# A change to a kernel

A Trainium2 kernel in raw Bass. Each change is traced through the code before it is run; then its result is given, and at the end why.

## The inputs

From the reference program:

~~~python
D_MODEL = 1024
BATCH = 1
SEQ = 256
DEPTH = 2
GRID_W = 64
CTX_LEN = 256
HEAD_DIM = 64
ROPE_PAIRS_PER_AXIS = HEAD_DIM // 4
ROPE_THETA = 10000.0
EPS = 1e-6
Q_BLOCK = 128
NA_HEADS = 8
WIN_ROWS = 8
WIN_COLS = 16
GQA_HEADS = 8
GQA_KV_HEADS = 2
NA_W = NA_HEADS * HEAD_DIM
GQA_Q_W = GQA_HEADS * HEAD_DIM
GQA_KV_W = GQA_KV_HEADS * HEAD_DIM
AB_SPLITS = [NA_W, 2 * NA_W, 3 * NA_W, 3 * NA_W + GQA_Q_W, 3 * NA_W + GQA_Q_W + GQA_KV_W]
AB_IN = 3 * NA_W + GQA_Q_W + 2 * GQA_KV_W
AB_OUT = NA_W + GQA_Q_W
DIFF_HEADS = D_MODEL // (2 * HEAD_DIM)
DIFF_W = DIFF_HEADS * 2 * HEAD_DIM
DIFF_IN = 3 * DIFF_W
N_EXPERTS = 64
TOP_K = 8
D_EXPERT = D_MODEL // 4
ROUTED_SCALE = 2.5
MOE_BLOCK = 128
N_EVEN = (DEPTH + 1) // 2
N_ODD = DEPTH // 2
kernel_name = 'hybrid_na_gqa_diffattn_moe_dit'
_drawn_inputs = setup_inputs
def setup_inputs(seed: int = 0) -> dict:
    key = jax.random.key(seed)
    keys = jax.random.split(key, 29)
    D, E, F = D_MODEL, N_EXPERTS, D_EXPERT
    def normal(i, shape, scale):
        return jax.random.normal(keys[i], shape, jnp.float32) * scale
    def gain(i, shape):
        return 1.0 + normal(i, shape, 0.05)
    return {
        'x': normal(0, (BATCH, SEQ, D), 1.0),
        'c': normal(1, (BATCH, D), 1.0),
        'ctx': normal(2, (BATCH, CTX_LEN, D), 1.0),
        'c_ctx': normal(3, (D,), 1.0),
        'ada_w': normal(4, (DEPTH, D, 6 * D), 0.5 * D ** -0.5),
        'ada_b': normal(5, (DEPTH, 6 * D), 0.02),
        'norm_mix': gain(6, (DEPTH, D)),
        'norm_ffn': gain(7, (DEPTH, D)),
        'ab_w_in': normal(8, (N_EVEN, D, AB_IN), D ** -0.5),
        'ab_w_out': normal(9, (N_EVEN, AB_OUT, D), AB_OUT ** -0.5),
        'na_rpb': normal(10, (N_EVEN, NA_HEADS, 2 * WIN_ROWS - 1, 2 * WIN_COLS - 1), 0.05),
        'gqa_q_gain': gain(11, (N_EVEN, HEAD_DIM)),
        'gqa_k_gain': gain(12, (N_EVEN, HEAD_DIM)),
        'diff_w_in': normal(13, (N_ODD, D, DIFF_IN), D ** -0.5),
        'diff_w_out': normal(14, (N_ODD, DIFF_W, D), DIFF_W ** -0.5),
        'diff_lq1': normal(15, (N_ODD, HEAD_DIM), 0.1),
        'diff_lk1': normal(16, (N_ODD, HEAD_DIM), 0.1),
        'diff_lq2': normal(17, (N_ODD, HEAD_DIM), 0.1),
        'diff_lk2': normal(18, (N_ODD, HEAD_DIM), 0.1),
        'diff_sub_gain': gain(19, (N_ODD, 2 * HEAD_DIM)),
        'router_w': normal(20, (DEPTH, D, E), D ** -0.5),
        'router_bias': normal(21, (DEPTH, E), 0.01),
        'expert_w_gate': normal(22, (DEPTH, E, D, F), D ** -0.5),
        'expert_w_up': normal(23, (DEPTH, E, D, F), D ** -0.5),
        'expert_w_down': normal(24, (DEPTH, E, F, D), F ** -0.5),
        'shared_w_gate': normal(25, (DEPTH, D, F), D ** -0.5),
        'shared_w_up': normal(26, (DEPTH, D, F), D ** -0.5),
        'shared_w_down': normal(27, (DEPTH, F, D), F ** -0.5),
        'final_norm': gain(28, (D,)),
    }
def setup_inputs(seed=0):
    import zlib
    import numpy as np
    out = dict(_drawn_inputs(seed))
    spreads = {}
    factors = {'na_rpb': 8.0,
     'gqa_q_gain': 5.254,
     'gqa_k_gain': 6.732,
     'diff_lk1': 2.781,
     'diff_lk2': 3.674,
     'diff_sub_gain': 3.006}
    for name, (base, spread) in spreads.items():
        noise = np.random.default_rng([zlib.crc32(name.encode()), seed]).standard_normal(out[name].shape)
        drawn = base * np.exp(spread * noise) if base else spread * noise
        out[name] = jnp.asarray(drawn.astype(out[name].dtype))
    for name, factor in factors.items():
        out[name] = (out[name] * factor).astype(out[name].dtype)
    return out
~~~

## The kernel

This version passes the check below. Parts that the changes do not touch are left out, as marked.

~~~python
from contextlib import ExitStack
import numpy as np
import concourse.bass as bass
from concourse import mybir
F32 = mybir.dt.float32
BF16 = mybir.dt.bfloat16
I32 = mybir.dt.int32
ALU = mybir.AluOpType
ACT = mybir.ActivationFunctionType
AX = mybir.AxisListType.X
P = 128
D = 1024
KD = D // P
# ... lines 14 to 17 left out
WIN_ROWS = 8
HEAD = 64
# ... lines 20 to 23 left out
DIFF_HEADS = 8
# ... lines 25 to 31 left out
LAM_INIT = 0.8 - 0.6 * float(np.exp(-0.3))
STREAMS = 2
TILES = (CTX + LAT) // P
SLOTS = 128
BIG = 16384
MASKED = -1e30
NA_ROWS = LAT // GRID_W
REL = NA_ROWS + 2
# ... lines 40 to 46 stand in the diff
    _at += _n
CONST_W = _at
def later_first(*lists):
    tagged = sorted(((i + 0.5) / len(l), n, g) for n, l in enumerate(lists) for i, g in enumerate(l))
# ... lines 51 to 55 left out
BATCH = 4
class Plan:
    def __init__(self, caps, rings, groups):
        self.caps = caps
        self.gu_ring, self.d_ring = rings
        units = [(rank, b) for group in groups for rank in group for b in range(caps[rank])]
        assert sorted(set(rank for rank, _ in units)) == list(range(E)) and len(units) == sum(caps)
        self.R = (len(units) + UNITS - 1) // UNITS
        self.U = self.R * UNITS
        self.units = units + [(-1, 0)] * (self.U - len(units))
        self.batches = (self.R + BATCH - 1) // BATCH
        self.seq, self.first_round, self.last_round = [], {}, {}
        for u, (rank, _) in enumerate(self.units):
            if rank >= 0:
                if rank not in self.first_round:
                    self.first_round[rank] = u // UNITS
                    self.seq.append(rank)
                self.last_round[rank] = u // UNITS
        self.at = {rank: q for q, rank in enumerate(self.seq)}
        for ring in rings:
            for q in range(ring, E):
                assert self.last_round[self.seq[q - ring]] < self.first_round[self.seq[q]]
        self.W = self.U + E
    def tiles(self, n):
        ranks = []
        for rank, _ in self.units[n * UNITS:(n + 1) * UNITS]:
# ... lines 82 to 89 left out
    def last(self, q):
# ... lines 91 to 99 left out
    def places(self):
        places, at = {}, 0
# ... lines 102 to 114 left out
def plan_of_512():
    caps = (6, 5) + (4,) * 7 + (3,) * 23 + (2,) * 31 + (1,)
    fours, threes, twos, one = range(2, 9), list(range(9, 32)), list(range(32, 63)), 63
    large = [(0, twos.pop(0)), (1, threes.pop(0))]
    trios = [(threes.pop(0), threes.pop(0), twos.pop(0)) for _ in range(11)]
    pairs = [(twos.pop(0), twos.pop(0)) for _ in range(9)]
# ... lines 121 to 123 left out
def plan_of_256():
    caps = (5,) * 2 + (4,) * 3 + (3,) * 5 + (2,) * 20 + (1,) * 34
    threes, twos, ones = list(range(5, 10)), list(range(10, 30)), list(range(30, 64))
# ... lines 127 to 129 left out
    pairs = [(twos.pop(0), twos.pop(0)) for _ in range(2)]
# ... lines 131 to 136 left out
def constants():
    c = np.zeros((P, PLAN_AT[-1]), np.float32)
    def put(name, a):
        c[:, CONST[name][0]:CONST[name][1]] = a
    p = np.arange(P)
    put("ident", np.eye(P))
    flip = np.zeros((P, P))
    for half in range(2):
        for i in range(GRID_W):
            flip[half * GRID_W + i, half * GRID_W + GRID_W - 1 - i] = 1.0
    put("flip", flip)
    put("before", p[:, None] < p[None, :])
    put("ones", np.ones((P, P)))
    put("iota", np.tile(np.arange(512), (P, 1)))
    pick = np.zeros((P, 2))
# ... lines 152 to 157 stand in the diff
    inside = (key[None] >= start[:, None]) & (key[None] < start[:, None] + WIN_COLS)
    put("na_mask", np.where(inside, 0.0, MASKED))
    t = np.arange(LAT)
    pairs = HEAD // 4
    freq = (np.float32(10000.0) ** (-np.arange(pairs, dtype=np.float32) / np.float32(pairs))).astype(np.float32)
    row, column = (t // GRID_W).astype(np.float32), (t % GRID_W).astype(np.float32)
    angle = np.concatenate([row[:, None] * freq, column[:, None] * freq], axis=-1).astype(np.float32)
    put("cos", np.cos(angle).reshape(2, P, ROPE).transpose(1, 0, 2).reshape(P, -1))
    put("sin", np.sin(angle).reshape(2, P, ROPE).transpose(1, 0, 2).reshape(P, -1))
    put("tok_hi", np.tile(P * np.arange(TILES) - BIG, (P, 1)))
    put("tok_lo", p[:, None])
    for i, plan in enumerate(PLANS):
        c[:, PLAN_AT[i]:PLAN_AT[i + 1]] = plan.array()
    return c
class Stage:
    def __init__(self, core, name):
        self.core, self.nc, self.name, self.sems = core, core.nc, name, []
        self.stack, self.sem_stack = ExitStack(), ExitStack()
        self.left_sems, self.left_stack = core.left
        self.cleared = not self.left_sems
    def __enter__(self):
        return self
    def sb(self, name, shape, dt=F32):
        return self.stack.enter_context(self.nc.sbuf_tensor(f"{self.name}_{name}", shape, dt))
    def sem(self, name):
        s = self.sem_stack.enter_context(self.nc.semaphore(f"{self.name}_{name}"))
        self.sems.append(s)
        return s
# ... lines 186 to 197 left out
class Chain:
    def __init__(self, eng, sem):
        self.eng, self.sem, self.n = eng, sem, 0
    def __call__(self, ins):
        self.n += 1
        ins.then_inc(self.sem, 1)
        self.eng.wait_ge(self.sem, self.n)
BLOCK = 512
STREAM = 4
AB_FIRST = 3
class Stream:
    def __init__(self, nc, wb, a):
        self.nc, self.wb, self.fed = nc, wb, 0
        self.loaded = [nc.alloc_semaphore(f"block_loaded{i}") for i in range(STREAM)]
        self.blocks, self.start, self.end = [], {}, {}
        ada = a["ada_w"].rearrange("l (p k) n -> l p k n", k=KD)
        for name, src in (("ada_first", ada[0][:, :, 0:2 * D]), ("ab_w_in", a["ab_w_in"][:, :, AB_FIRST * BLOCK:].rearrange("o (k p) n -> p (o k) n", p=P)),
                          ("ab_w_in_rest", a["ab_w_in"][:, :, 0:AB_FIRST * BLOCK].rearrange("o (k p) n -> p (o k) n", p=P)),
                          ("ada_rest", ada[0][:, :, 2 * D:]), ("ada1", ada[1]), ("ab_w_out", a["ab_w_out"].rearrange("o (k p) n -> p (o k) n", p=P)),
                          ("diff_w_kv", a["diff_w_in"][:, :, D:].rearrange("o (k p) n -> p (o k) n", p=P)),
                          ("diff_w_q", a["diff_w_in"][:, :, 0:D].rearrange("o (k p) n -> p (o k) n", p=P)),
                          ("diff_w_out", a["diff_w_out"].rearrange("o (k p) n -> p (o k) n", p=P))):
            self.start[name] = len(self.blocks)
            width = src.shape[-1]
            for c in range(0, width, BLOCK):
                self.blocks.append(src[:, :, c:min(c + BLOCK, width)])
            self.end[name] = len(self.blocks)
    def feed(self, sp, upto, first, used=None):
        for n in range(self.fed, upto):
            if n - STREAM >= first:
                sp.wait_ge(*used(n - STREAM - first))
            src = self.blocks[n]
            sp.dma_start(self.at(n)[:, :, 0:src.shape[-1]], src).then_inc(self.loaded[n % STREAM], 16)
        self.fed = max(self.fed, upto)
    def at(self, n):
        return self.wb[:, n % STREAM, :].rearrange("p (k n) -> p k n", n=BLOCK)
    def take(self, pe, n):
        pe.wait_ge(self.loaded[n % STREAM], 16 * (n // STREAM + 1))
        return self.at(n)
class Core:
    def __init__(self, nc, ctx, a):
        def sb(name, shape, dt=F32):
            return ctx.enter_context(nc.sbuf_tensor(name, shape, dt))
        self.nc = nc
        self.left = [], ExitStack()
        self.x = sb("x_res", [P, TILES, D])
        self.const = sb("const", [P, CONST_W])
        self.cols = sb("cols", [P, P])
        self.mod = sb("mod", [P, 2, 6 * KD, STREAMS])
        self.amp = sb("amp", [P, 2, 2, STREAMS, KD])
        self.hT = sb("hT", [P, KD, TILES * P])
        self.silu = sb("silu", [P, KD, 32])
        self.wb = sb("wb", [P, STREAM, KD * BLOCK])
        self.pool = sb("pool", [P, 5, 2 * D])
        self.stream = Stream(nc, self.wb, a)
        self.ps = ctx.enter_context(nc.psum_tensor("ps", [P, 8, 512], F32))
        self.xn = self.piece(0, 2)
    def c(self, name):
        return self.const[:, CONST[name][0]:CONST[name][1]]
# ... lines 257 to 259 left out
    def gate_column(self, layer, which, stream, k):
        return self.mod[:, layer, (2 + 3 * which) * KD + k, stream:stream + 1]
    def shift_column(self, layer, which, stream, k):
        return self.mod[:, layer, 3 * which * KD + k, stream:stream + 1]
class Modulation:
    def __init__(self, core, st, jobs, first, sum_banks, col_banks):
        self.core, self.jobs, self.first = core, jobs, first
        self.sum_banks, self.col_banks = sum_banks, col_banks
        self.part = st.sb("part", [P, 2, BLOCK])
        self.sums_ready, self.part_ready = st.sem("sums_ready"), st.sem("part_ready")
        self.colsum_ready, self.col_done = st.sem("colsum_ready"), st.sem("col_done")
    def used(self, n):
        return self.sums_ready, n + 1
    def pe_sums(self, pe, n):
        core, nc = self.core, self.core.nc
# ... lines 275 to 282 stand in the diff
            mm = nc.tensor.matmul(core.ps[g:g + 32, bank, :], core.silu[:, k, :], w[:, k, :], start=k < 4,
                                  stop=k >= 4, skip_group_check=True, tile_position=(0, g))
        mm.then_inc(self.sums_ready, 1)
    def pe_columns(self, pe, n):
        core, nc = self.core, self.core.nc
        pe.wait_ge(self.part_ready, n + 1)
        if n >= len(self.col_banks):
            pe.wait_ge(self.col_done, n - len(self.col_banks) + 1)
        bank = self.col_banks[n % len(self.col_banks)]
        for j in range(4):
            mm = nc.tensor.matmul(core.ps[:, bank, 2 * j:2 * j + 2], self.part[:, n % 2, j * P:(j + 1) * P],
                                  core.c("pick"), start=True, stop=True)
        mm.then_inc(self.colsum_ready, 1)
    def dve_part(self, dve, n):
        dve.wait_ge(self.sums_ready, n + 1)
        if n >= 2:
            dve.wait_ge(self.colsum_ready, n - 1)
        bank = self.sum_banks[n % len(self.sum_banks)]
        self.core.nc.vector.tensor_copy(self.part[:, n % 2, :], self.core.ps[:, bank, :]).then_inc(self.part_ready, 1)
    def dve_take(self, dve, n):
        dve.wait_ge(self.colsum_ready, n + 1)
        layer, block = self.jobs[n]
        out = self.core.mod[:, layer].rearrange("p j s -> p (j s)")[:, 8 * block:8 * block + 8]
# ... lines 306 to 329 stand in the diff
        self.ss, self.rs = st.sb("ss", [P, TILES]), st.sb("rs", [P, 3, TILES])
        self.sq_ready, self.var_ready, self.root_ready = st.sem("sq"), st.sem("var"), st.sem("root")
        self.row_ready, self.inverse = st.sem("row"), st.sem("inverse")
    def act_square(self, act, i):
# ... lines 334 to 349 left out
MOD_BLOCKS = 6 * D // BLOCK
MOD_FIRST = 2 * D // BLOCK
def modulation(core, a):
    nc = core.nc
    with Stage(core, "adaln") as st:
        rows = st.sb("rows", [P, P])
        cond = st.sb("cond", [P, STREAMS, KD])
        tmp = st.sb("tmp", [P, 2, STREAMS * KD])
        const_in, rows_in, cond_in = (st.sem(n) for n in ("const_in", "rows_in", "cond_in"))
        x_in = [st.sem(f"x_in{s}") for s in range(STREAMS)]
# ... lines 360 to 362 left out
        with nc.Block() as block:
            @block.sync
            def _(sp):
# ... lines 366 to 373 left out
                sp.dma_start(rows[0:nb, :], a["ada_b"].rearrange("l (j p) -> (l j) p", p=P)).then_inc(rows_in, 16)
                sp.dma_start(rows[nb:nb + 16, :], a["norm_mix"].rearrange("l (j p) -> (l j) p", p=P)).then_inc(rows_in, 16)
                sp.dma_start(rows[nb + 16:nb + 32, :], a["norm_ffn"].rearrange("l (j p) -> (l j) p", p=P)).then_inc(rows_in, 16)
# ... lines 377 to 388 left out
            def _(pe):
# ... lines 390 to 397 left out
                pe.wait_ge(rows_in, 48)
                nc.tensor.transpose(core.ps[:, 6, 0:P], rows[:], core.c("ident")).then_inc(rowsT, 1)
# ... lines 400 to 419 left out
def norm_transpose(core, layer, which, streams, sync=None):
    nc = core.nc
    name = f"norm{layer}{which}"
    with Stage(core, name) as st:
        xn = core.xn
        turned, taken = st.sem("turned"), [st.sem("taken_dve"), st.sem("taken_act")]
# ... lines 426 to 430 left out
        with nc.Block() as block:
# ... lines 432 to 437 left out
            def _(act):
                for n in range(1, len(items), 2):
                    act.wait_ge(turned, n + 1)
                    out, src, amp, shift = scaled(n)
                    nc.scalar.activation(out, src, ACT.Identity, scale=amp, bias=shift).then_inc(taken[1], 1)
            @block.tensor
            def _(pe):
                for n, (i, s, k) in enumerate(items):
# ... lines 446 to 450 left out
                    mm.then_inc(turned, 1)
            @block.vector
            def _(dve):
                for n in range(0, len(items), 2):
                    dve.wait_ge(turned, n + 1)
                    out, src, amp, shift = scaled(n)
                    nc.vector.tensor_scalar(out, src, amp, shift, ALU.mult, ALU.add).then_inc(taken[0], 1)
# ... lines 458 to 469 left out
class QKNorm:
    ITEMS = [("q", c) for c in range(4)] + [("k", g) for g in range(GQA_KV)]
    def __init__(self, core, st, a, w):
        self.core, self.a, self.w = core, a, w
        self.gain = st.sb("gain", [P, 2, HEAD])
        self.sq = st.sb("sq", [P, TILES, GQA_HEADS * HEAD])
        self.ss = st.sb("ss", [P, 4, TILES * GQA_HEADS])
        self.sk = st.sb("sk", [P, 4, TILES * GQA_KV])
        self.tmp = st.sb("tmp", [P, 4, GQA_HEADS * ROPE])
        self.kdup = st.sb("kdup", [P, TILES, GQA_KV, 2, HEAD])
        self.gains_in, self.own = st.sem("gains_in"), st.sem("own")
        self.var_ready, self.root_ready = st.sem("var_ready"), st.sem("root_ready")
        self.qk_ready, self.turned = st.sem("qk_ready"), st.sem("turned")
        self.taken = [st.sem("taken_dve"), st.sem("taken_act")]
    def load(self, sp):
        sp.dma_start(self.gain[:, 0, :], self.a["gqa_q_gain"].to_broadcast([P, HEAD])).then_inc(self.gains_in, 16)
        sp.dma_start(self.gain[:, 1, :], self.a["gqa_k_gain"].to_broadcast([P, HEAD])).then_inc(self.gains_in, 16)
# ... lines 487 to 494 left out
    def act_take(self, act):
        for n in range(1, len(self.ITEMS), 2):
            act.wait_ge(self.turned, n + 1)
            self.core.nc.scalar.copy(*self.place(n)).then_inc(self.taken[1], 1)
    def dve_take(self, dve):
        for n in range(0, len(self.ITEMS), 2):
            dve.wait_ge(self.turned, n + 1)
            self.core.nc.vector.tensor_copy(*self.place(n)).then_inc(self.taken[0], 1)
    def dve_norm(self, dve):
        core, nc = self.core, self.core.nc
        gain, sq, ss, sk, tmp, kdup = self.gain, self.sq, self.ss, self.sk, self.tmp, self.kdup
        q, k = self.w.qb, self.w.kvb[:, :, 0:GQA_KV * HEAD]
        link = Chain(dve, self.own)
# ... lines 508 to 538 left out
    def pe_turn(self, pe):
        nc = self.core.nc
        pe.wait_ge(self.qk_ready, 1)
        for n, (kind, c) in enumerate(self.ITEMS):
            for t in range(TILES):
                src = self.w.qb[:, t, c * P:(c + 1) * P] if kind == "q" else \
                    self.kdup[:, t, c].rearrange("p u d -> p (u d)")
                mm = nc.tensor.transpose(self.core.ps[:, n, t * P:(t + 1) * P], src, self.core.c("ident"))
            mm.then_inc(self.turned, 1)
def project_even(core, a, w):
    nc = core.nc
    widths = [BLOCK] * 4 + [2 * GQA_KV * HEAD]
    rows = 2 * WIN_ROWS - 1
    first = core.stream.start["ab_w_in"]
    with Stage(core, "proj0") as st:
# ... lines 554 to 556 left out
        blocks = [3, 4, 0, 1, 2]
# ... lines 558 to 617 left out
def attend_even(core, w):
    nc = core.nc
    with Stage(core, "attn0") as st:
# ... lines 621 to 624 left out
        scored, max_ready, exp_ready, recip_ready = (
            st.sem(n) for n in ("scored", "max_ready", "exp_ready", "recip_ready"))
        norm_pool, norm_act = st.sem("norm_pool"), st.sem("norm_act")
        turned, pT_ready, summed, out_done = st.sem("turned"), st.sem("pT_ready"), st.sem("summed"), st.sem("out_done")
# ... lines 629 to 638 stand in the diff
            else:
                eng.wait_ge(norm_pool, n - (n + 1) // 3 + 1)
        def keys(s):
            return CTX if s == 0 else CTX + LAT
# ... lines 643 to 653 left out
        with nc.Block() as block:
# ... lines 655 to 659 left out
            def _(pe):
                def score(m):
# ... lines 662 to 665 left out
                    for e in range(2):
# ... lines 667 to 669 left out
                        mm = nc.tensor.matmul(core.ps[:, 2 * (m % 2) + e, 0:keys(s)], qT[base:base + HEAD, t * P:(t + 1) * P],
                                              kT[base:base + HEAD, 0:keys(s)], start=True, stop=not local,
                                              skip_group_check=True)
                        if not local:
                            mm.then_inc(scored, 1)
                    for e in range(2):
                        h = items[2 * m + e][0]
                        if h < NA_HEADS and s == 1:
                            bias = w.bias[:, h, 2 - 2 * i:2 - 2 * i + NA_ROWS, :].rearrange("p u c -> p (u c)")
                            nc.tensor.matmul(core.ps[:, 2 * (m % 2) + e, CTX:CTX + LAT], core.c("flip"), bias, start=False,
                                             stop=True, skip_group_check=True).then_inc(scored, 1)
                def turn(n):
# ... lines 682 to 684 left out
                    for kt in range(keys(items[n][1]) // P):
                        mm = nc.tensor.transpose(core.ps[:, 4 + n % 2, kt * P:(kt + 1) * P],
                                                 pn[:, n % 4, kt * P:(kt + 1) * P], core.c("ident"))
                    mm.then_inc(turned, 1)
                def weigh(g):
# ... lines 690 to 693 left out
                    for kt in range(keys(s) // P):
                        for e in range(2):
                            h = items[4 * g + e][0]
                            mm = nc.tensor.matmul(core.ps[HEAD * e:HEAD * (e + 1), 6, 0:CTX],
                                                  values(h, kt), pT[:, (2 * g + e) % 4, kt, :], start=kt == 0,
                                                  stop=kt == keys(s) // P - 1, skip_group_check=True,
                                                  tile_position=(0, HEAD * e))
                    mm.then_inc(summed, 1)
# ... lines 702 to 717 stand in the diff
                    dve.wait_ge(scored, n + 1)
                    if n >= 4:
                        wait_normed(dve, n - 4)
                    bank = 2 * (n // 2 % 2) + n % 2
                    nc.vector.tensor_reduce(mx[:, n % 4, 0:1], core.ps[:, bank, 0:keys(items[n][1])], AX,
# ... lines 723 to 729 left out
                def take_turned(n):
                    nk = keys(items[n][1])
                    g, i, e = n // 4, n // 2 % 2, n % 2
                    dve.wait_ge(turned, n + 1)
                    if g >= 2:
                        dve.wait_ge(summed, g - 1)
# ... lines 736 to 756 stand in the diff
                    c, s = items[4 * g][0] // 2, items[4 * g][1]
                    act.wait_ge(summed, g + 1)
                    nc.scalar.copy(core.hT[:, c, s * CTX:(s + 1) * CTX],
                                   core.ps[:, 6, 0:CTX]).then_inc(out_done, 1)
                def exp(n):
                    nk = keys(items[n][1])
                    bank = 2 * (n // 2 % 2) + n % 2
                    act.wait_ge(max_ready, n + 1)
                    nc.scalar.activation(p[:, n % 4, 0:nk], core.ps[:, bank, 0:nk], ACT.Exp, bias=mx[:, n % 4, 1:2],
                                         accum_out=mx[:, n % 4, 2:3]).then_inc(exp_ready, 1)
                def scale(n):
                    nk = keys(items[n][1])
                    act.wait_ge(recip_ready, n + 1)
                    if n >= 4:
                        act.wait_ge(turned, n - 3)
                    nc.scalar.activation(pn[:, n % 4, 0:nk], p[:, n % 4, 0:nk], ACT.Copy,
                                         scale=mx[:, n % 4, 3:4]).then_inc(norm_act, 1)
                for m in range(pairs):
                    exp(2 * m)
                    exp(2 * m + 1)
# ... lines 777 to 782 stand in the diff
                    take_out(g)
            @block.gpsimd
            def _(pool):
                for n in (n for n in range(len(items)) if n % 3 != 2):
                    nk = keys(items[n][1])
                    pool.wait_ge(recip_ready, n + 1)
                    if n >= 4:
                        pool.wait_ge(turned, n - 3)
                    nc.gpsimd.tensor_scalar(pn[:, n % 4, 0:nk], p[:, n % 4, 0:nk], mx[:, n % 4, 3:4], None,
                                            ALU.mult).then_inc(norm_pool, 1)
def project_out(core, layer, which_w, tiles, oT_at, ffn_gate, sw):
    nc = core.nc
    streams = sorted({t // 2 for t in tiles})
    NT = len(tiles)
    with Stage(core, f"out{layer}") as st:
# ... lines 798 to 803 left out
        turned, h_dve, h_act = st.sem("turned"), st.sem("h_dve"), st.sem("h_act")
        first = core.stream.start[which_w]
# ... lines 806 to 813 left out
        with nc.Block() as block:
# ... lines 815 to 819 left out
            def _(pe):
# ... lines 821 to 826 left out
                            mm = nc.tensor.matmul(core.ps[:, 6 + half, k * P:(k + 1) * P], core.c("ones"),
                                                  diag[:, i, 4 * half + k, :], start=True, stop=True)
                    mm.then_inc(spread, 1)
                def turn(i):
# ... lines 831 to 836 left out
                    for k in range(KD):
                        mm = nc.tensor.transpose(core.ps[:, turn_bank(i) + k // 4, (k % 4) * P:(k % 4 + 1) * P],
                                                 core.xn[:, i, k * P:(k + 1) * P], core.c("ident"))
                        if k % 4 == 3:
                            mm.then_inc(turned, 1)
# ... lines 842 to 846 left out
                            mm = nc.tensor.matmul(core.ps[:, 2 * i + half, k * P:(k + 1) * P], core.c("ones"),
                                                  diag[:, i, 4 * half + k, :], start=True, stop=True)
# ... lines 849 to 865 left out
            def _(dve):
                def take_h(i):
                    dve.wait_ge(turned, 2 * i + 1)
                    for k in range(4):
                        out, src, amp, shift = h_part(i, k)
# ... lines 871 to 874 left out
                        ins = nc.vector.tensor_scalar(diag[:, i, k, :], core.c("ident"),
                                                      core.gate_column(layer, 0, s, k), None, ALU.mult)
# ... lines 877 to 881 left out
                for n, (t, half) in enumerate(items):
# ... lines 883 to 885 left out
                                ins = nc.vector.tensor_scalar(diag[:, i, k, :], core.c("ident"),
                                                              core.gate_column(layer, 1, s, k), None, ALU.mult)
# ... lines 888 to 890 left out
                    cols = slice(half * 512, (half + 1) * 512)
                    nc.vector.tensor_tensor(prod[:, n % 2, :], core.ps[:, n % 4, :],
                                            grow[:, streams.index(t // 2), cols], ALU.mult).then_inc(own, 1)
# ... lines 894 to 904 left out
            def _(act):
                def take_h(i):
                    act.wait_ge(turned, 2 * i + 2)
                    for k in range(4, KD):
                        out, src, amp, shift = h_part(i, k)
# ... lines 910 to 925 left out
class EvenBuffers:
    def __init__(self, core, stack):
        nc = core.nc
        def sb(name, shape):
            return stack.enter_context(nc.sbuf_tensor(name, shape, F32))
        self.qaT, self.kaT, self.va, self.qb, self.qbT = (core.piece(i) for i in range(5))
        self.kvb = sb("kvb", [P, TILES, 2 * GQA_KV * HEAD])
        self.kbT = sb("kbT", [P, GQA_KV, 512])
        self.bias = sb("na_bias", [P, NA_HEADS, REL, GRID_W])
        self.rpb_rows = nc.dram_tensor("rpb_rows", (NA_HEADS * (2 * WIN_ROWS - 1), P), F32, kind="Internal").ap()
# ... lines 936 to 941 left out
class SharedWeights:
    def __init__(self, core, stack, a, layer):
        nc = core.nc
        def sb(name, shape):
            return stack.enter_context(nc.sbuf_tensor(f"{name}{layer}", shape, F32))
        self.a, self.layer = a, layer
        self.places, width = PLANS[layer].places()
        self.rw, self.bias, self.table = sb("rw", [P, KD, E]), sb("rbias", [P, E]), sb("table", [P, width])
        self.wgu, self.wd = sb("sh_wgu", [P, KD, 2, F]), sb("sh_wd", [P, KF, D])
        self.rw_in, self.bias_in, self.wgu_in, self.wd_in, self.table_in = (
            nc.alloc_semaphore(f"{n}{layer}") for n in ("rw_in", "bias_in", "wgu_in", "wd_in", "table_in"))
# ... lines 953 to 955 left out
        a, layer = self.a, self.layer
# ... lines 957 to 962 left out
class Routing:
    def __init__(self, core, stack, a, layer, tiles, out):
        nc = core.nc
        NT = len(tiles)
        self.out = out
        self.layer, self.plan, self.tiles = layer, PLANS[layer], tiles
        self.streams = sorted({t // 2 for t in tiles})
        self.ffn_gate = stack.enter_context(nc.sbuf_tensor(f"ffn_gate{layer}", [P, len(self.streams), D], F32))
        self.h_rows = nc.dram_tensor(f"h_rows{layer}", (NT * P, D), F32, kind="Internal").ap()
        if out is None:
            self.y_rows = nc.dram_tensor(f"y_rows{layer}", (NT * P * TOP_K, D), F32, kind="Internal").ap()
        self.gu_in = [nc.alloc_semaphore(f"gu_in{layer}_{i}") for i in range(self.plan.gu_ring)]
        def by_partition(t):
            return t[layer].rearrange("e (p k) f -> e p (k f)", p=P)
        self.gate_src, self.up_src = by_partition(a["expert_w_gate"]), by_partition(a["expert_w_up"])
        self.down_src = by_partition(a["expert_w_down"])
# ... lines 979 to 984 left out
    def of(self, src, e):
        return src[bass.ds(e, 1)].rearrange("o p n -> (o p) n")
    def load_gate_up(self, sp, q, e):
        s = q % self.plan.gu_ring
        sp.dma_start(self.slots[s][:, 0, :], self.of(self.gate_src, e)).then_inc(self.gu_in[s], 16)
        sp.dma_start(self.slots[s][:, 1, :], self.of(self.up_src, e)).then_inc(self.gu_in[s], 16)
def feed_forward(core, r, sw, final_norm):
    nc = core.nc
    plan, layer, tiles = r.plan, r.layer, r.tiles
# ... lines 994 to 999 left out
    last = r.out is not None
    XS = RING - 1 if last else RING
    with Stage(core, f"ffn{layer}") as st:
# ... lines 1003 to 1026 left out
        part = st.sb("part", [P, 3, BATCH])
        gate = st.sb("gate", [P, plan.batches * BATCH])
        index = st.sb("index", [P, plan.batches * BATCH, 2], I32)
# ... lines 1030 to 1041 left out
        if last:
            tok = st.sb("tok", [P, plan.batches * BATCH])
            back_hot = sw.rw[:].rearrange("p k e -> p (k e)").rearrange("p (i c) -> p i c", i=2)
            gain = core.pool[:, 3, D:2 * D]
# ... lines 1046 to 1061 left out
        turned, taken, rows_out = st.sem("turned"), st.sem("taken"), st.sem("rows_out")
# ... lines 1063 to 1127 left out
        def pe_shared_down(pe, i):
# ... lines 1129 to 1137 left out
            bank = sh_bank(i)
# ... lines 1139 to 1143 left out
        def dve_shared_add(dve, i):
# ... lines 1145 to 1149 left out
            bank = sh_bank(i)
# ... lines 1151 to 1155 left out
        def wd_at(s, half, k):
            at = k * D + half * 512
            return wd[s][:, at:at + 512]
        def sp_gate_up(sp, q):
            if q >= GU:
                sp.wait_ge(gu_ready, plan.last(q - GU) + 1)
# ... lines 1162 to 1164 left out
        def sp_down(sp, q):
            if q >= DR:
                sp.wait_ge(down1_ready, plan.last(q - DR) + 1)
# ... lines 1168 to 1173 left out
            sp.dma_start(wd[q % DR], r.of(r.down_src, r.expert(sp, q))).then_inc(d_in[q % DR], 16)
# ... lines 1175 to 1199 left out
        def pe_info(pe, b):
# ... lines 1201 to 1203 left out
            for m, n in enumerate(plan.batch_rounds(b)):
                for i in range(NT):
                    at = info_at + 18 * m
# ... lines 1207 to 1210 left out
        def dve_info(dve, b, link):
            m = len(plan.batch_rounds(b))
            lo, hi = b * BATCH, b * BATCH + m
            dve.wait_ge(info_sum, b + 1)
            sums = core.ps[:, info_bank, info_at:info_at + 18 * m].rearrange("p (m c) -> p m c", c=18)
            mine = own_slots[:].rearrange("p (o c) -> p o c", o=1).to_broadcast([P, m, 16])
# ... lines 1217 to 1228 left out
        def pe_turn(pe, n, half):
            s = n % XS
            if half == 0:
                pe.wait_ge(gathered[s], 16 * (n // XS) + 16)
            if last and half == 1:
                pe.wait_ge(xa_ready, n + 1)
            elif n >= 1:
                pe.wait_ge(xb_ready if last else (xa_ready, xb_ready)[half], n)
            for k in range(4 * half, 4 * half + 4):
                mm = nc.tensor.transpose(core.ps[:, x_bank(half), (k % 4) * P:(k % 4 + 1) * P], xs[:, s, k:D:KD],
                                         core.c("ident"))
            mm.then_inc((xa_turned, xb_turned)[half], 1)
# ... lines 1241 to 1283 left out
                mm = nc.tensor.transpose(core.ps[:, hid_bank, k * P:(k + 1) * P], hid[:, n % 2, k:F:KF], core.c("ident"))
# ... lines 1285 to 1291 left out
        def pe_down(pe, n, half):
# ... lines 1293 to 1298 left out
            elif n >= 1:
                pe.wait_ge(y1_ready if last else (y0_ready, y1_ready)[half], n)
            for k in range(KF):
                for q, lo, width in plan.tiles(n):
                    mm = nc.tensor.matmul(core.ps[lo:lo + width, down_bank(half), :], hidT[:, n % 2, k, lo:lo + width],
                                          wd_at(q % DR, half, k), start=k == 0, stop=k == KF - 1,
                                          skip_group_check=True, tile_position=(0, lo))
# ... lines 1306 to 1309 left out
            nc.vector.tensor_scalar(back_hot[:, n % 2, :], core.c("iota")[:, 0:T], tok[:, n:n + 1], None,
                                    ALU.is_equal).then_inc(back_ready, 1)
# ... lines 1312 to 1343 left out
        def dve_final(dve, i):
# ... lines 1345 to 1351 left out
            nc.vector.scalar_tensor_tensor(out=core.xn[:, i, :], in0=core.x[:, tiles[i], :], scalar=rs[:, 2, i:i + 1],
                                           in1=gain, op0=ALU.mult, op1=ALU.mult).then_inc(done, 1)
# ... lines 1354 to 1379 left out
        def fb_sp(sp, b, e, n):
            sp.wait_ge(fb_free, n + 1)
            for dst, src in ((wgu[0][:, 0, :], r.gate_src), (wgu[0][:, 1, :], r.up_src), (wd[0], r.down_src)):
                sp.dma_start(dst, r.of(src, e)).then_inc(fb_w_in, 16)
# ... lines 1384 to 1429 left out
                nc.vector.tensor_scalar(back_hot[:, 0, :], core.c("iota")[:, 0:T], fb_sum[:, 4:5], None,
                                        ALU.is_equal).then_inc(fb_back, 1)
# ... lines 1432 to 1459 left out
                mm = nc.tensor.transpose(core.ps[:, 6, k * P:(k + 1) * P], hid[:, 0, k:F:KF], core.c("ident"))
# ... lines 1461 to 1590 left out
                    nc.vector.tensor_tensor_scan(work[:, i, :], core.c("ones")[:, 0:E], mask[:, i, :], 0.0,
                                                 ALU.mult, ALU.add)
# ... lines 1593 to 1611 left out
                nc.vector.tensor_scalar(hits[0:E], core.c("ident")[0:E, 0:E], one[0:E, 2:3], None,
                                        ALU.mult).then_inc(capd_ready, 1)
# ... lines 1614 to 1711 left out
                    nc.tensor.matmul(core.ps[:, 7, 256:256 + E], core.c("ones"), mask[:, j, :], start=j == 0, stop=j == NT - 1)
# ... lines 1713 to 1754 left out
                nc.tensor.matmul(core.ps[:, 7, 448:448 + E], core.c("ones")[0:E], hits[0:E], start=True,
                                 stop=True).then_inc(cap_sum, 1)
# ... lines 1757 to 1791 left out
    first = core.stream.start["diff_w_kv"]
# ... lines 1793 to 1800 left out
        turned, h_dve, h_act = st.sem("turned"), st.sem("h_dve"), st.sem("h_act")
# ... lines 1802 to 1933 left out
        turned, taken = st.sem("turned"), [st.sem("taken_dve"), st.sem("taken_act")]
# ... lines 1935 to 1964 left out
                def take(n):
                    dve.wait_ge(turned, n + 1)
                    nc.vector.tensor_copy(target(*items[n]), core.ps[:, n % 8, 0:CTX]).then_inc(taken[0], 1)
# ... lines 1968 to 2108 left out
        own, var_ready, root_ready, o_ready, turned, taken = (
            st.sem(n) for n in ("own", "var_ready", "root_ready", "o_ready", "turned", "taken"))
# ... lines 2111 to 2141 left out
                        mm = nc.tensor.transpose(core.ps[:, n, i * P:(i + 1) * P], sq[:, 4 * n + i, :], core.c("ident"))
                    mm.then_inc(turned, 1)
class OddBuffers:
    def __init__(self, core):
        self.nc = core.nc
        self.k, self.v = core.piece(0, 2), core.piece(2, 2)
        self.q = core.pool[:, 4, :].rearrange("p (t d) -> p t d", t=2)
    def more(self, stack):
        def sb(name, shape):
            return stack.enter_context(self.nc.sbuf_tensor(name, shape, F32))
# ... lines 2152 to 2164 left out
        core = Core(nc, ctx, a)
# ... lines 2166 to 2200 left out
~~~

## The check

Each version is built for the chip and then run in the instruction-level simulator with its race detector on. The run must end, and the outputs must be finite and agree with the reference within bounds. A version can fail by a data race, a semaphore race, a deadlock, NaN or inf, wrong values, a read of memory that it has not written, or a refusal by the build. The simulator fills memory that was never written with NaN and refuses most reads of bytes that still belong to an earlier tile. The race detector takes semaphore waits and drains, with what follows from them, as order. Queue order serves between TensorE's matmuls and transposes, except in the row-tile case below; on another engine it does not order a compute instruction's write after an earlier compute instruction's read, whatever the distance. It also counts as data races, when nothing orders them, two engines on one PSUM bank and 32-partition quadrant, reads included; two matmuls from different row tiles of one tiling mode into one bank and quadrant; and two Pool instructions in which different Q7 cores both read or both write the same 16 partitions, the cores being counted from each operand's start partition. A wait on an engine's compute instruction covers its earlier compute instructions. Most reads of SBUF or PSUM bytes last written under another tensor's name are refused, padding included.

## Change 1, to the kernel above

~~~diff
--- before.py
+++ after.py
@@ -40,7 +40,7 @@
 ROPE = HEAD // 2
 CONST = {}
 _at = 0
-for _name, _n in (("ident", P), ("flip", P), ("before", P), ("ones", P), ("iota", 512), ("pick", 2),
+for _name, _n in (("ident", P), ("flip", P), ("before", P), ("ones", P), ("iota", 512), ("pick", 2), ("fours", P // 4),
                   ("na_mask", GRID_W), ("cos", 2 * ROPE), ("sin", 2 * ROPE), ("tok_hi", TILES),
                   ("tok_lo", 1)):
     CONST[_name] = (_at, _at + _n)
@@ -152,6 +152,7 @@
     for g in range(4):
         pick[32 * g, 0] = pick[32 * g + 1, 1] = 1.0
     put("pick", pick)
+    put("fours", p[:, None] // 4 == np.arange(P // 4)[None])
     col = GRID_W - 1 - p % GRID_W
     start = np.clip(col - WIN_COLS // 2, 0, GRID_W - WIN_COLS)
     key = np.arange(GRID_W)
@@ -275,8 +276,6 @@
         w = core.stream.take(pe, self.first + n)
         if n >= len(self.sum_banks):
             pe.wait_ge(self.part_ready, n - len(self.sum_banks) + 1)
-        if n >= 1 and self.sum_banks == self.col_banks:
-            pe.wait_ge(self.col_done, n)
         bank = self.sum_banks[n % len(self.sum_banks)]
         for k in range(KD):
             g = 32 * (k % 4)
@@ -306,24 +305,85 @@
         self.core.nc.vector.tensor_copy(out, self.core.ps[:, self.col_banks[n % len(self.col_banks)],
                                                           0:8]).then_inc(self.col_done, 1)
     def dve_finish(self, dve, link):
+        dve.wait_ge(self.col_done, len(self.jobs))
+        for layer in sorted({l for l, _ in self.jobs}):
+            self.dve_finish_layer(link, layer)
+    def dve_finish_layer(self, link, layer):
         core, nc = self.core, self.core.nc
-        dve.wait_ge(self.col_done, len(self.jobs))
         per = BLOCK // P
-        for layer in sorted({l for l, _ in self.jobs}):
-            mine = [b for l, b in self.jobs if l == layer]
-            lo, hi = per * min(mine), per * (max(mine) + 1)
+        mine = [b for l, b in self.jobs if l == layer]
+        lo, hi = per * min(mine), per * (max(mine) + 1)
+        for s in range(STREAMS):
+            m = core.mod[:, layer, lo:hi, s]
+            link(nc.vector.tensor_tensor(m, m, core.cols[:, 6 * KD * layer + lo:6 * KD * layer + hi], ALU.add))
+        for which in range(2):
+            at = (3 * which + 1) * KD
+            if not lo <= at < hi:
+                continue
+            gain = core.cols[:, 12 * KD + 16 * which + KD * layer:][:, 0:KD]
             for s in range(STREAMS):
-                m = core.mod[:, layer, lo:hi, s]
-                link(nc.vector.tensor_tensor(m, m, core.cols[:, 6 * KD * layer + lo:6 * KD * layer + hi], ALU.add))
-            for which in range(2):
-                at = (3 * which + 1) * KD
-                if not lo <= at < hi:
-                    continue
-                gain = core.cols[:, 12 * KD + 16 * which + KD * layer:][:, 0:KD]
-                for s in range(STREAMS):
-                    link(nc.vector.scalar_tensor_tensor(out=core.amp[:, layer, which, s, :],
-                                                        in0=core.mod[:, layer, at:at + KD, s], scalar=1.0,
-                                                        in1=gain, op0=ALU.add, op1=ALU.mult))
+                link(nc.vector.scalar_tensor_tensor(out=core.amp[:, layer, which, s, :],
+                                                    in0=core.mod[:, layer, at:at + KD, s], scalar=1.0,
+                                                    in1=gain, op0=ALU.add, op1=ALU.mult))
+class LateModulation(Modulation):
+    def __init__(self, core, st, jobs, first, bank, rows):
+        self.core, self.jobs, self.first, self.bank = core, jobs, first, bank
+        self.part = st.sb("part", [P, 2, BLOCK])
+        self.sums_ready, self.part_ready = st.sem("sums_ready"), st.sem("part_ready")
+        self.rows_in = [st.sem(f"rows_in{i}") for i in range(2)]
+        self.layer_turned, self.layer_taken = st.sem("layer_turned"), st.sem("layer_taken")
+        self.layers = sorted({l for l, _ in jobs})
+        self.of = {l: [n for n, job in enumerate(jobs) if job[0] == l] for l in self.layers}
+        self.sums, self.turns = 0, 0
+        self.rows = {l: rows[:, i * BLOCK:(i + 1) * BLOCK] for i, l in enumerate(self.layers)}
+    def pe_sums(self, pe, n):
+        core, nc = self.core, self.core.nc
+        w = core.stream.take(pe, self.first + n)
+        if n >= 1:
+            pe.wait_ge(self.part_ready, n)
+        if self.turns:
+            pe.wait_ge(self.layer_taken, self.turns)
+        self.sums = n + 1
+        for k in range(KD):
+            g = 32 * (k % 4)
+            mm = nc.tensor.matmul(core.ps[g:g + 32, self.bank, :], core.silu[:, k, :], w[:, k, :], start=k < 4,
+                                  stop=k >= 4, skip_group_check=True, tile_position=(0, g))
+        mm.then_inc(self.sums_ready, 1)
+    def dve_part(self, dve, n):
+        dve.wait_ge(self.sums_ready, n + 1)
+        if n >= 2:
+            dve.wait_ge(self.rows_in[n % 2], 32 * (n // 2))
+        self.core.nc.vector.tensor_copy(self.part[:, n % 2, :], self.core.ps[:, self.bank, :]).then_inc(self.part_ready, 1)
+    def act_rows(self, act, n):
+        layer, _ = self.jobs[n]
+        at = 8 * self.of[layer].index(n)
+        act.wait_ge(self.part_ready, n + 1)
+        for s in range(STREAMS):
+            act.dma_start(self.rows[layer][at + 4 * s:at + 4 * s + 4, :],
+                          self.part[s:s + 97:32, n % 2, :]).then_inc(self.rows_in[n % 2], 16)
+    def pe_turn(self, pe, layer):
+        core, nc = self.core, self.core.nc
+        last, blocks = self.of[layer][-1], len(self.of[layer])
+        self.turns += 1
+        pe.wait_ge(self.part_ready, self.sums)
+        for i in range(2):
+            pe.wait_ge(self.rows_in[i], 32 * ((last + 2 - i) // 2))
+        for j in range(4):
+            mm = nc.tensor.matmul(core.ps[:, self.bank, 2 * blocks * j:2 * blocks * (j + 1)],
+                                  self.rows[layer][0:8 * blocks, j * P:(j + 1) * P],
+                                  core.c("fours")[0:8 * blocks, 0:2 * blocks], start=True, stop=True)
+        mm.then_inc(self.layer_turned, 1)
+    def dve_layer(self, dve, layer, link):
+        at, blocks = self.layers.index(layer), len(self.of[layer])
+        dve.wait_ge(self.layer_turned, at + 1)
+        first = self.jobs[self.of[layer][0]][1]
+        out = self.core.mod[:, layer, 4 * first:4 * (first + blocks), :].rearrange("p (n j) s -> p j n s", j=4)
+        turned = self.core.ps[:, self.bank, 0:8 * blocks].rearrange("p (j n s) -> p j n s", j=4, s=STREAMS)
+        for j in range(4):
+            ins = self.core.nc.vector.tensor_copy(out[:, j], turned[:, j])
+        ins.then_inc(self.layer_taken, 1)
+        dve.wait_ge(self.layer_taken, at + 1)
+        self.dve_finish_layer(link, layer)
 class RowNorm:
     def __init__(self, core, st, tiles):
         self.core, self.tiles = core, tiles
@@ -629,10 +689,12 @@
         own, rest_own = st.sem("own"), st.sem("rest_own")
         items = [(2 * c + e, s, i) for c in range(HEADS // 2) for s in range(STREAMS) for i in range(2) for e in range(2)]
         pairs = len(items) // 2
-        rest = Modulation(core, st, [(0, b) for b in range(MOD_FIRST, MOD_BLOCKS)] + [(1, b) for b in range(MOD_BLOCKS)],
-                        core.stream.start["ada_rest"], [7], [7])
+        rest = LateModulation(core, st, [(0, b) for b in range(MOD_FIRST, MOD_BLOCKS)] + [(1, b) for b in range(MOD_BLOCKS)],
+                              core.stream.start["ada_rest"], 7, core.pool[:, 3, :])
         jobs = len(rest.jobs)
-        sums_at = {m: [j for j in range(jobs) if j * pairs // jobs == m] for m in range(pairs)}
+        SPREAD = pairs - 4
+        sums_at = {m: [j for j in range(jobs) if j * SPREAD // jobs == m] for m in range(pairs + 4)}
+        turn_at = {m: [l for l in rest.layers if rest.of[l][-1] in sums_at.get(m - 3, [])] for m in range(pairs + 4)}
         def wait_normed(eng, n):
             if n % 3 == 2:
                 eng.wait_ge(norm_act, n // 3 + 1)
@@ -702,16 +764,15 @@
                 for m in range(pairs + 4):
                     if m < pairs:
                         score(m)
-                        for j in sums_at[m]:
-                            rest.pe_sums(pe, j)
+                    for l in turn_at[m]:
+                        rest.pe_turn(pe, l)
+                    for j in sums_at[m]:
+                        rest.pe_sums(pe, j)
                     if 2 <= m < pairs + 2:
                         turn(2 * m - 4)
                         turn(2 * m - 3)
                     if m >= 4 and m % 2 == 0:
                         weigh((m - 4) // 2)
-                    if m < pairs:
-                        for j in sums_at[m]:
-                            rest.pe_columns(pe, j)
             @block.vector
             def _(dve):
                 def take_max(n):
@@ -736,21 +797,20 @@
                     nc.vector.tensor_copy(pT[:, (2 * g + e) % 4, 0:nk // P, i * P:(i + 1) * P],
                                           core.ps[:, 4 + n % 2, 0:nk].rearrange("p (k q) -> p k q", q=P)
                                           ).then_inc(pT_ready, 1)
+                link = Chain(dve, rest_own)
                 for m in range(pairs + 2):
                     if m < pairs:
                         take_max(2 * m)
                         take_max(2 * m + 1)
-                        for j in sums_at[m]:
-                            rest.dve_part(dve, j)
+                    for l in turn_at[m]:
+                        rest.dve_layer(dve, l, link)
+                    for j in sums_at[m]:
+                        rest.dve_part(dve, j)
                     for e in range(2):
                         if m >= 2:
                             take_turned(2 * m - 4 + e)
                         if m < pairs:
                             recip(2 * m + e)
-                    if m < pairs:
-                        for j in sums_at[m]:
-                            rest.dve_take(dve, j)
-                rest.dve_finish(dve, Chain(dve, rest_own))
             @block.scalar
             def _(act):
                 def take_out(g):
@@ -777,6 +837,9 @@
                     for n in (2 * m, 2 * m + 1):
                         if n % 3 == 2:
                             scale(n)
+                    if m >= 1:
+                        for j in sums_at[m - 1]:
+                            rest.act_rows(act, j)
                     if m >= 5 and m % 2 == 1:
                         take_out((m - 5) // 2)
                 for g in range(pairs // 2 - 2, pairs // 2):
~~~

### Trace

1. Hunks in order.
 - `CONST` gains `("fours", P // 4)`: 32 columns, so later offsets move by 32.
 - `constants()` puts `p // 4 == column`.
 - `Modulation.pe_sums` loses its `col_done` wait.
 - `dve_finish` is split, with `dve_finish_layer` holding the loop body.
 - New `LateModulation`: PSUM bank 7, `part`, rows in `core.pool[:, 3, :]`, semaphores `rows_in0`, `rows_in1`, `layer_turned`, `layer_taken`, and DMAs from the scalar queue.
 - `attend_even`: `rest` uses it, with new `SPREAD`, `sums_at` and `turn_at`. PE, DVE and ACT loops are reordered, and `dve_take` and `pe_columns` go.

2. Schedule. `jobs` is 8 for layer 0 (blocks 4 to 11) plus 12 for layer 1, so 20. With 16 heads, `items` is 64 and `pairs` 32, so `SPREAD` is 28. Job j stands at 28j//20: 0, 1, 2, 4, 5, 7, 8, 9 for jobs 0 to 7; 11, 12, 14, 15, 16, 18, 19, 21, 22, 23, 25, 26 for jobs 8 to 19. Layer 0 turns at m = 12 and layer 1 at m = 29. PE runs to 35, DVE to 33, and ACT issues job 19 at m = 27. Every job and turn is reached on every engine.

3. Does the removed `if n >= 1 and self.sum_banks == self.col_banks` matter to the remaining `Modulation`? It mattered for `[7], [7]`, and that caller has moved away. The bank lists of the adaln caller are left out. The call that printed equal lists is gone, so nothing printed needs the wait.

4. Bank 7 between PE and DVE. `pe_sums(n)` waits `part_ready, n`, which covers the copy of job n-1. `pe_turn(0)` stands after job 8 has been summed, so `self.sums` is 9 and it waits `part_ready >= 9`; every earlier bank read is done. Job 9 then waits `layer_taken >= 1`, which the last of four DVE copies raises; a wait on it covers the earlier three. At m = 29 `self.sums` is 20. `dve_part` and `dve_layer` wait `sums_ready` and `layer_turned`. No reader meets a writer.

5. `part` reuse. `dve_part(n)` waits `rows_in[n % 2] >= 32 * (n // 2)`. For n = 2 that is 32: job 0's two DMAs. For n = 9 it is 128: jobs 1, 3, 5, 7. For n = 19 it is 288: nine odd jobs. Each equals all earlier DMAs of that slot, so the overwrite follows complete landing.

6. Can the wait in `pe_turn` be met by increments of a later job? For layer 0, `last` is 7 and both waits are 128. Job 8 shares `rows_in[0]` and may be issued before PE gets there. The Trainium skill's DMA page warns that two in-flight DMAs on one semaphore can fill each other's count. Here job 8's DMA needs `part_ready >= 9`, whose copy first waited `rows_in[0] >= 128`. So its increments start only after jobs 0, 2, 4, 6 landed in full. Jobs 9 and up are summed after the turn. For layer 1, `last` 19 gives 32*10 = 320 for both, which is ten jobs each, all of them. The count is unambiguous, and no `rows_in` DMA is in flight at the stage's end.

7. Deadlock. DVE step 2, `dve_part(2)`, needs job 0's DMA, at ACT step 1. That step needs max and recip of items 2 and 3, done at DVE step 1. Tightest middle run: job 12 at step 16 needs job 10 (step 14, ACT step 15); ACT step 15 precedes on DVE's step 15 and PE's step 15. `scale(n)` waits `turned, n - 3`, item at most 2m-3, which PE turns in step m. PE step m waits only on `part_ready` from earlier DVE steps. At m = 12 PE waits job 7's DMA (ACT step 10) and `part_ready` 9 (DVE step 11); DVE step 12 has done `take_max` after `score(12)` and waits for `layer_turned`. PE reaches it without needing DVE step 12. Layer 1: ACT step 27 against PE step 29. No cycle appears.

8. Values. `part[s:s+97:32]` picks partitions s, s+32, s+64, s+96: the four rows `pick` summed. They land at rows 8i+4s+g of the layer, i being the job's index. `fours` adds rows with p//4 = 2i+s, so column 2·blocks·j + 2i + s holds the sum for feature j·128+p. `"p (j n s) -> p j n s"` reads exactly that. The output view `"p (n j) s -> p j n s"` addresses index 4(first+i)+j, equal to the old `8 * block` placement with s innermost. Layer 0: first 4, mod 16 to 47; layer 1: 0 to 47. The mapping is the same.

9. `dve_finish_layer`: layer 0 has lo 16, hi 48, so only which = 1 (at 32) is scaled, as before; layer 1 does both. The preceding `dve.wait_ge(self.layer_taken, at + 1)` orders the same-engine read of `mod`. One `Chain` spans both layers, so its count continues.

10. Operands of the turn. lhsT is rows[0:64 or 0:96] by 128 columns, rhs is `fours`[0:64, 0:16] or [0:96, 0:24]; both start at partition 0. Outputs span 64 or 96 columns of one bank. Four `start=True` matmuls hit disjoint columns; the PSUM page says start clears bits and not data, and nothing accumulates after. K = 64 or 96 uses the row tile at 0, the sums span all rows, and DVE semaphores lie between the two kinds.

11. DMA operands. SBUF to SBUF, leading dimension stepping 32 partitions, then 512 contiguous elements. The DMA page faults partition steps in non-leading dims; this one is in dim 0. Issue from ACT is HWDGE, with no cast. `act.wait_ge(self.part_ready, n + 1)` orders the read of `part`.

12. Are the bytes of `core.pool[:, 3, :]` free? That piece is `qb`, columns 0 to 1023 of 2048 being used. Its printed readers are `dve_norm` and `pe_turn` of `QKNorm`, in the earlier stage. The attention uses `qaT`/`qbT`-style transposed operands; lines 621 to 624 and 643 to 653, with the setup of `p` and `pn`, are left out. The tensor name remains `pool`, and rows 0:64 or 0:96 are all written before the turn. No printed conflict exists.

13. `fours` is loaded with the constants; the load lines are left out, and lookups go by name. Growth is 128 bytes per partition plus two semaphores; the total cannot be formed.

14. Weighing. No fault is found. The riskiest new access is the PE read of `rows` written by ACT DMAs, closed by `pe.wait_ge(self.rows_in[i], 32 * ((last + 2 - i) // 2))` together with the DVE gate of step 6. Residual doubt lies in unseen users of pool piece 3 and in the space total. The forecast is a pass.

Verdict before the run: it passes the check (chance of passing: 86 in 100).

### Result

The version passed the check. It also gave the right result on a Trainium2 chip.

## Why change 1 passed

A near version deadlocked:

~~~text
DeadlockException: Deadlock detected!
simulate(): machine quiescent with 37 timeline(s) still parked — deadlock:
  Core 0: DVE waits for PE, PE waits for DVE.
  The program has branches, so an instruction said to be still to come may never run.
  Core 0: DVE is stuck at I-1838 (EventSemaphore, just before kernel.py:355): attn0_sums_ready (Sem153) is 8 and must be >= 9. PE I-1079 (Matmult, kernel.py:348) would add 1, but comes 7 instructions after I-1072, where PE is stuck; 11 more instructions would add to it.
  Core 0: PE is stuck at I-1072 (M
~~~

From that version to this one:

~~~diff
--- before.py
+++ after.py
@@ -335,4 +335,5 @@
         self.layers = sorted({l for l, _ in jobs})
         self.of = {l: [n for n, job in enumerate(jobs) if job[0] == l] for l in self.layers}
+        self.sums, self.turns = 0, 0
         self.rows = {l: rows[:, i * BLOCK:(i + 1) * BLOCK] for i, l in enumerate(self.layers)}
     def pe_sums(self, pe, n):
@@ -341,7 +342,7 @@
         if n >= 1:
             pe.wait_ge(self.part_ready, n)
-        turned = sum(self.of[l][-1] < n for l in self.layers)
-        if turned:
-            pe.wait_ge(self.layer_taken, turned)
+        if self.turns:
+            pe.wait_ge(self.layer_taken, self.turns)
+        self.sums = n + 1
         for k in range(KD):
             g = 32 * (k % 4)
@@ -364,5 +365,6 @@
         core, nc = self.core, self.core.nc
         last, blocks = self.of[layer][-1], len(self.of[layer])
-        pe.wait_ge(self.part_ready, last + 1)
+        self.turns += 1
+        pe.wait_ge(self.part_ready, self.sums)
         for i in range(2):
             pe.wait_ge(self.rows_in[i], 32 * ((last + 2 - i) // 2))
@@ -801,4 +803,6 @@
                         take_max(2 * m)
                         take_max(2 * m + 1)
+                    for l in turn_at[m]:
+                        rest.dve_layer(dve, l, link)
                     for j in sums_at[m]:
                         rest.dve_part(dve, j)
@@ -808,6 +812,4 @@
                         if m < pairs:
                             recip(2 * m + e)
-                    for l in turn_at[m]:
-                        rest.dve_layer(dve, l, link)
             @block.scalar
             def _(act):
~~~

The tightest spot is PSUM bank 7 around the first turn. Layer 0 ends with job 7 at m = 9, so its turn falls at m = 12, but job 8, of layer 1, is summed at m = 11, before it.

The near version counted finished layers by job number: `turned = sum(self.of[l][-1] < n for l in self.layers)` gives 1 for n = 8. PE then waited for `layer_taken` before job 8, while the turn that leads to it came later on PE's own queue. The message fits: DVE wants `attn0_sums_ready` at 9 and has 8, and 11 further adders match jobs 9 to 19. PE's line is cut off, but PE waits for DVE at I-1072, the first of job 8's eight matmuls, and DVE has already copied job 7, so `part_ready` is at 8 and the `layer_taken` wait is the one left.

Here `if self.turns:` counts turns already issued, so job 8 passes. The turn must then let job 8's copy out of bank 7, which `pe.wait_ge(self.part_ready, self.sums)` does with 9; `last + 1` would ask for only 8. Job 9 stands at m = 12 after the turn and waits for `layer_taken`, so DVE must run `dve_layer` before `dve_part(9)`. The near order had it after, a second cycle (not run).

The deciding rule is from the code: a wait must not depend on work queued behind it.

The trace in hindsight. The forecast was right. Step 4 decided it, with job 8 summed before the turn, `self.sums` at 9 and job 9 gated by `layer_taken >= 1`.

Step 7, "That step needs max and recip of items 2 and 3": ACT step 1 scales only item 2, as 3 % 3 is 0, so only item 2's recip is needed there.

Step 7, "PE step m waits only on `part_ready` from earlier DVE steps": at m = 12 job 9 also waits for `layer_taken`, raised in DVE step 12, and the turn waits for `rows_in`. The place of `dve_layer` before `dve_part(9)` was not tested.

Steps 12 and 13 leaned on left-out lines; the result settles the doubts about pool piece 3 and space.

To carry over. When one PSUM bank is shared between running sums and a delayed turn, compare each wait's count with what has been issued by then on that queue, taking the jobs that fall between a layer's last sum and its turn, and check the consumer's order in the same trip.
